# A change to a kernel

A Trainium2 kernel in raw Bass. Each change is traced through the code before it is run; then its result is given, and at the end why.

## The inputs

From the reference program:

~~~python
D_MODEL = 1024
BATCH = 1
SEQ = 512
DEPTH = 1
N_META = 16
GRID_W = 64
MLA_HEADS = 8
MLA_NOPE = 64
MLA_ROPE = 32
MLA_V = 64
MLA_QK = MLA_NOPE + MLA_ROPE
Q_LORA = 384
KV_LORA = 256
NA_HEADS = 8
NA_HEAD_DIM = 64
NA_MAX_ROWS = 8
NA_KW = 16
D_FF = 2816
Q_BLOCK = 128
ROPE_THETA = 10000.0
EPS = 1e-6
MLA_WIDTH = MLA_HEADS * MLA_V
NA_WIDTH = NA_HEADS * NA_HEAD_DIM
IN_SPLITS = (Q_LORA, KV_LORA, MLA_ROPE, NA_WIDTH, NA_WIDTH, NA_WIDTH, D_MODEL, D_MODEL)
IN_WIDTH = Q_LORA + KV_LORA + MLA_ROPE + 3 * NA_WIDTH + 2 * D_MODEL
kernel_name = 'hybrid_mla_natten_macaron_block'
_drawn_inputs = setup_inputs
def setup_inputs(seed: int = 0) -> dict:
    key = jax.random.key(seed)
    ks = jax.random.split(key, 24)
    def dense(k, shape, fan_in):
        return jax.random.normal(k, shape, jnp.float32) * fan_in ** -0.5
    def gain(k, shape):
        return 1.0 + 0.02 * jax.random.normal(k, shape, jnp.float32)
    L = DEPTH
    return {
        'x': jax.random.normal(ks[0], (BATCH, SEQ, D_MODEL), jnp.float32),
        'meta_tokens': jax.random.normal(ks[1], (N_META, D_MODEL), jnp.float32),
        'ffn1_norm': gain(ks[2], (L, D_MODEL)),
        'ffn1_w_gate': dense(ks[3], (L, D_MODEL, D_FF), D_MODEL),
        'ffn1_w_up': dense(ks[4], (L, D_MODEL, D_FF), D_MODEL),
        'ffn1_w_down': dense(ks[5], (L, D_FF, D_MODEL), D_FF),
        'mix_norm': gain(ks[6], (L, D_MODEL)),
        'w_in': dense(ks[7], (L, D_MODEL, IN_WIDTH), D_MODEL),
        'mla_q_a_norm': gain(ks[8], (L, Q_LORA)),
        'mla_w_uq': dense(ks[9], (L, Q_LORA, MLA_HEADS * MLA_QK), Q_LORA),
        'mla_kv_a_norm': gain(ks[10], (L, KV_LORA)),
        'mla_w_ukv': dense(ks[11], (L, KV_LORA, MLA_HEADS * (MLA_NOPE + MLA_V)), KV_LORA),
        'mla_q_head_norm': gain(ks[12], (L, MLA_QK)),
        'mla_k_head_norm': gain(ks[13], (L, MLA_QK)),
        'na_q_head_norm': gain(ks[14], (L, NA_HEAD_DIM)),
        'na_k_head_norm': gain(ks[15], (L, NA_HEAD_DIM)),
        'na_rel_bias': 0.02 * jax.random.normal(ks[16], (L, NA_HEADS, 2 * NA_MAX_ROWS - 1, 2 * NA_KW - 1), jnp.float32),
        'w_branch_a': dense(ks[17], (L, MLA_WIDTH, D_MODEL), MLA_WIDTH),
        'w_branch_b': dense(ks[18], (L, NA_WIDTH, D_MODEL), NA_WIDTH),
        'w_out': dense(ks[19], (L, D_MODEL, D_MODEL), D_MODEL),
        'ffn2_norm': gain(ks[20], (L, D_MODEL)),
        'ffn2_w_gate': dense(ks[21], (L, D_MODEL, D_FF), D_MODEL),
        'ffn2_w_up': dense(ks[22], (L, D_MODEL, D_FF), D_MODEL),
        'ffn2_w_down': dense(ks[23], (L, D_FF, D_MODEL), D_FF),
    }
def setup_inputs(seed=0):
    import zlib
    import numpy as np
    out = dict(_drawn_inputs(seed))
    spreads = {}
    factors = {'ffn1_norm': 6.468,
     'mix_norm': 8.0,
     'mla_q_a_norm': 8.0,
     'mla_kv_a_norm': 8.0,
     'mla_q_head_norm': 8.0,
     'mla_k_head_norm': 8.0,
     'na_q_head_norm': 8.0,
     'na_k_head_norm': 8.0,
     'na_rel_bias': 60.853,
     'ffn2_norm': 20.24}
    for name, (base, spread) in spreads.items():
        noise = np.random.default_rng([zlib.crc32(name.encode()), seed]).standard_normal(out[name].shape)
        drawn = base * np.exp(spread * noise) if base else spread * noise
        out[name] = __import__('jax').numpy.asarray(drawn.astype(out[name].dtype))
    for name, factor in factors.items():
        out[name] = (out[name] * factor).astype(out[name].dtype)
    return out
~~~

## The kernel

This version passes the check below. Parts that the changes do not touch are left out, as marked.

~~~python
from contextlib import ExitStack
import numpy as np
import concourse.bass as bass
from concourse import mybir
F32 = mybir.dt.float32
F32R = mybir.dt.float32r
BF16 = mybir.dt.bfloat16
ALU = mybir.AluOpType
ACT = mybir.ActivationFunctionType
AX = mybir.AxisListType
P = 128
D = 1024
DK = D // P
SEQ = 512
META = 16
T = SEQ + META
HALF = T // 2
FF = 2816
FC = FF // P
EPS = 1e-6
CONSTS = 5
PIECE = 1024
SLOTS = 3
HEADS = 8
PAIRS = HEADS // 2
QK = 96
NOPE = 64
ROPE = 32
HD = 64
QL = 384 // P
KL = 256 // P
ROWS = 8
BLK = 16
NEG = -1e30
G_FFN1, G_MIX, G_FFN2, G_QA, G_KVA, G_NAQ, G_NAK, G_MQ, G_MK = 0, 8, 16, 24, 27, 29, 30, 31, 32
C_FFN1 = 0
C_LAT = C_FFN1 + 3 * FC
C_NA = C_LAT + 6
C_V = C_NA + 3 * PAIRS
C_GATE = C_V + 1
C_OUT = C_GATE + 3 * DK
C_FFN2 = C_OUT + DK
N_PIECES = C_FFN2 + 3 * FC
UP_W = KL * P + QL * 2 * QK
NA_STEP = ("T8p q:0:3 S0 T9p q:3:6 S1 q:6:8 PVp S2 T0 k:0:2 S3 .v T1 k:2:4 S4 T2 k:4:6 S5 T3 k:6:8 S6 T4 "
           "S7 PV0 st v:0:1 T5 v:1:2 S8 T6 v:2:3 .na S9 .nb T7 v:3:5")
M_STEP = ("k0 T8p S0 T9p q0 S1 PVp z0 S2 t0 T0 S3 .v .a0 T1 .b0 S4 .s k1 T2 S5 q1 T3 S6 T4 z1 t1 S7 PV0 T5 .a1 S8 T6 .b1 "
          "S9 T7")
NA_LAST = ("T8p k0 S0 T9p q0 S1 PVp z0 S2 T0 t0 S3 .v .a0 T1 k1 .b0 S4 T2 q1 S5 V0 T3 z1 S6 t1 T4 .a1 S7 V1 PV0 .b1 T5 S8 V2 T6 "
           "S9 T7")
M_LAST = "T8p S0 T9p S1 PVp S2 T0 S3 .v T1 S4 .s T2 S5 T3 S6 T4 S7 PV0 T5 S8 T6 S9 T7"
DRAIN = "T8p T9p PVp"
S_PAIR = {"S0": 0, "S1": 1, "S2": 0, "PVp": 1, "S3": 0, "S4": 1, "S5": 0, "S6": 1, "S7": 0, "PV0": 1,
          "S8": 0, "S9": 1}
T_PAIR, FILL_PAIR = 2, 3
UNITS = 10
PROB = (0, 1, 2, 0, 1, 2, 0, 1, 2, 3)
PROB_USER = ("T6", "T7", "T8p", "T0", "T1", "T2", "T3", "T4", "T5", "T9p")
PARTS = {"v": 5, "q": DK, "k": DK}
NA_KEYS = ((0, 0), (0, 2), (0, 3), (1, 4), (2, 4))
def psum_pair(name):
    return S_PAIR[name] if name in S_PAIR else T_PAIR if name[0] == "T" else FILL_PAIR
class Plan:
    def __init__(self, j, b, step, last):
        self.j, self.b = j, b
        work = [[(n, int(lo or 0), int(hi or 1)) for n, lo, hi in ((x + "::").split(":")[:3] for x in o.split())]
                for o in (step, last, DRAIN)]
        first = [w for w in work[0] if w[0][-1] != "p"]
        self.work = [first, work[0], work[0], work[1], work[2]]
        self.jobs = [[n for n, lo, hi in w if hi == PARTS.get(n, 1) or (lo, hi) == (0, 1) and n not in PARTS]
                     for w in self.work]
        self.jobs = [[n for n in names if n[0] != "."] for names in self.jobs]
    def _count(self, start, i, names, name):
        here = [n for n in self.jobs[i if isinstance(i, int) else 1] if n in names]
        at = here.index(name) if name in here else len([n for n in here if n in names])
        if isinstance(i, int):
            return start + sum(n in names for step in self.jobs[:i] for n in step) + at
        per = sum(n in names for n in self.jobs[1])
        return start + sum(n in names for n in self.jobs[0]) - per + at + per * i
    def job(self, name, i):
        return self._count(self.j, i, {n for w in self.jobs for n in w}, name) + 1
    def prior(self, name, i):
        p = psum_pair(name)
        return self._count(self.b[p], i, {n for w in self.jobs for n in w if psum_pair(n) == p}, name)
    def at(self, name, i):
        return psum_pair(name), self.job(name, i), self.prior(name, i)
    def after(self):
        every = [n for w in self.jobs for n in w]
        return [self.b[p] + sum(psum_pair(n) == p for n in every) for p in range(4)], self.j + len(every)
def ds(start, n=1):
    return slice(start, start + n) if isinstance(start, int) else bass.ds(start, n)
def at_start(i):
    return isinstance(i, int) and i == 0
def block_at(x):
    return (0, META) if x == 0 else (META + P * (x - 1), P)
class Own:
    def __init__(self, eng, semaphore):
        self.eng, self.semaphore = eng, semaphore
        self.base = self.n = self.per = self.i = 0
    def after(self, instruction):
        instruction.then_inc(self.semaphore, 1)
        self.n += 1
        self.eng.wait_ge(self.semaphore, self.base + self.n + (self.per * self.i if self.per else 0))
    def enter(self, per, i):
        self.base, self.n, self.per, self.i = self.base + self.n, 0, per, i
    def leave(self, steps):
        assert self.n == self.per, (self.n, self.per)
        self.base, self.n, self.per = self.base + self.per * steps, 0, 0
def build(nc, weights, up_weights, xT, gains, mats, rope, mask, bias, out):
    n_pieces = weights.shape[0]
    assert n_pieces == N_PIECES
    with ExitStack() as ctx:
        def sb(name, shape, dt=F32):
            return ctx.enter_context(nc.sbuf_tensor(name, shape, dt))
        def sem(name):
            return ctx.enter_context(nc.semaphore(name))
        TILE = 4 * T
        place = [nc.sbuf_base + -nc.sbuf_base % 32]
        def take(size):
            place[0] += size
            return place[0] - size
        def at(name, byte, shape, dt=F32):
            return nc.alloc_sbuf_tensor_at(name, shape, dt, offset=byte)
# ... lines 124 to 159 left out
        MASK_W = sum(P * (b - a) for a, b in (NA_KEYS[1], NA_KEYS[2], NA_KEYS[4]))
# ... lines 161 to 198 left out
        ps = ctx.enter_context(nc.psum_tensor("ps", [P, 8, 512], F32))
# ... lines 200 to 239 left out
        def pair(p):
            return ps[:, 2 * p:2 * p + 2, 0:HALF]
        def two(ap):
            return ap.rearrange("p (a c) -> p a c", a=2)
        dve = Own(nc.vector, dve_own)
        def wait(eng, semaphore, value):
            if not isinstance(value, int) or value > 0:
                eng.wait_ge(semaphore, value)
        def split_hi(c, i, left):
            s = c % SLOTS
            nc.scalar.wait_ge(loaded[s], 16 * (c // SLOTS + 1 + i))
            wait(nc.scalar, jobs, left)
            nc.scalar.activation(w_hi[:, s, :], w_raw[:, s, :], ACT.Copy).then_inc(hi_done, 1)
        def split_lo(c, i):
            s = c % SLOTS
            nc.vector.wait_ge(hi_done, c + 1 + 3 * i)
            nc.vector.tensor_tensor(w_lo[:, s, :], w_raw[:, s, :], w_hi[:, s, :],
                                    ALU.subtract).then_inc(lo_done, 1)
        def weight(c, k, width=P):
            s = c % SLOTS
            return w_hi[:, s, k * width:(k + 1) * width], w_lo[:, s, k * width:(k + 1) * width]
        def three_passes(dst, w, r, first, last, rows=P):
            for n, (x, y) in enumerate(((w[0], r[0]), (w[0], r[1]), (w[1], r[0]))):
                for a in range(2):
                    mm = nc.tensor.matmul(dst[0:rows, a, :], x, y[:, a * HALF:(a + 1) * HALF],
                                          start=first and n == 0, stop=last and n == 2)
            return mm
        def x_tile(k):
            return x_hi[:, k, :], x_lo[:, k, :]
        def act_norm_squares(v, p, job, h_ready):
            for m in range(DK):
                nc.scalar.wait_ge(*h_ready[m])
                if m >= 2:
                    nc.scalar.wait_ge(sq_used, (DK - 1) * v + m - 1)
                nc.scalar.activation(sq[:, m % 2, :], h[:, m, :], ACT.Square).then_inc(sq_ready, 1)
            nc.scalar.wait_ge(jobs, job)
            wait(nc.scalar, rstd_ready, v)
            nc.scalar.activation(two(rms[:]), pair(p), ACT.Sqrt, bias=eps[:, 0:1],
                                 scale=1.0 / D).then_inc(free[p], 1)
        def pe_norm_sums(v, p, prior):
            wait(nc.tensor, free[p], prior)
            for m in range(DK):
                nc.tensor.wait_ge(sq_ready, DK * v + m + 1)
                for a in range(2):
                    mm = nc.tensor.matmul(pair(p)[:, a, :], ones[:], sq[:, m % 2, a * HALF:(a + 1) * HALF],
                                          start=m == 0, stop=m == DK - 1)
                mm.then_inc(jobs if m == DK - 1 else sq_used, 1)
        def act_norm_hi(v):
            for m in range(DK):
                nc.scalar.wait_ge(xs_ready, DK * v + m + 1)
                nc.scalar.activation(x_hi[:, m, :], xs[:, m % 2, :], ACT.Copy).then_inc(x_hi_done, 1)
# ... lines 291 to 303 left out
        DOWN_PAIR = (2, 3, 0, 1, 2, 3, 2, 3)
        def up_prior(b, p, i):
            return b[p] if isinstance(i, int) and i == 0 else b[p] + 2 * i - 1
        def down_prior(b, m, i):
            p = DOWN_PAIR[m]
            if p < 2:
                return b[p] + 2 * i - (1 if isinstance(i, int) and i == FC else 0)
            return b[p] + 3 * i - 3 + (0, 0, 0, 0, 1, 1, 2, 2)[m]
        def up_job(j, which, i):
            return j + 1 + which if isinstance(i, int) and i == 0 else j + 10 * i - 7 + which
        def down_tile_job(j, m, i):
            return j + 10 * i - (7 if isinstance(i, int) and i == FC else 5) + m
        def after_ffn(b, j):
            return [b[0] + 2 * FC, b[1] + 2 * FC, b[2] + 3 * FC, b[3] + 3 * FC], j + 10 * FC
        def pe_ffn(f, v, c, b):
            def up(p, cc, ii, i):
                nc.tensor.wait_ge(lo_done, cc + 1 + 3 * ii)
                wait(nc.tensor, free[p], up_prior(b, p, i))
                for k in range(DK):
                    if isinstance(i, int) and i == 0 and p == 0:
                        nc.tensor.wait_ge(x_split, DK * v + k + 1)
                    mm = three_passes(pair(p), weight(cc, k), x_tile(k), k == 0, k == DK - 1)
                mm.then_inc(jobs, 1)
            def down(cc, ii, i):
                nc.tensor.wait_ge(lo_done, cc + 1 + 3 * ii)
                nc.tensor.wait_ge(hid_split, FC * f + i)
                for m in range(DK):
                    p = DOWN_PAIR[m]
                    wait(nc.tensor, free[p], down_prior(b, m, i))
                    three_passes(pair(p), weight(cc, m), (hid_hi[:], hid_lo[:]), True, True).then_inc(jobs, 1)
            def step(i):
                up(0, c - 1, i, i)
                up(1, c, i, i)
                down(c + 1, i, i)
# ... lines 338 to 344 left out
            def gate(i):
                nc.scalar.wait_ge(jobs, up_job(j, 0, i))
                if not (isinstance(i, int) and i == 0):
                    nc.scalar.wait_ge(free[1], up_prior(b, 1, i - 1) + 1)
                nc.scalar.activation(two(silu[:]), pair(0), ACT.Silu).then_inc(free[0], 1)
            def hidden(i):
                nc.scalar.wait_ge(free[1], up_prior(b, 1, i) + 1)
                if not (isinstance(i, int) and i == 0):
                    nc.scalar.wait_ge(jobs, down_tile_job(j, DK - 1, i))
                nc.scalar.activation(hid_hi[:], hid[:], ACT.Copy).then_inc(hid_hi_done, 1)
            def step(i):
                split_hi(c + 1, i, down_tile_job(j, DK - 1, i - 1) if not (isinstance(i, int) and i == 1)
                         else up_job(j, 1, 0))
                gate(i)
                split_hi(c + 2, i, up_job(j, 0, i))
                if not (isinstance(i, int) and i == FC - 1 and c + 3 * FC >= n_pieces):
                    split_hi(c + 3, i, up_job(j, 1, i))
                hidden(i)
# ... lines 363 to 370 left out
            def up(i):
                nc.vector.wait_ge(jobs, up_job(j, 1, i))
                nc.vector.wait_ge(free[0], up_prior(b, 0, i) + 1)
                wait(nc.vector, hid_split, FC * f + i)
                nc.vector.tensor_tensor(two(hid[:]), pair(1), two(silu[:]), ALU.mult).then_inc(free[1], 1)
            def down(i):
                for m in range(DK):
                    nc.vector.wait_ge(jobs, down_tile_job(j, m, i))
                    nc.vector.scalar_tensor_tensor(two(h[:, m, :]), pair(DOWN_PAIR[m]), 0.5, two(h[:, m, :]),
                                                   ALU.mult, ALU.add).then_inc(free[DOWN_PAIR[m]], 1)
            def step(i):
                split_lo(c + 1, i)
                split_lo(c + 2, i)
                up(i)
                down(i)
                if not (isinstance(i, int) and i == FC - 1 and c + 3 * FC >= n_pieces):
                    split_lo(c + 3, i)
# ... lines 388 to 394 left out
        def pool_ffn(f):
            with nc.gpsimd.Fori(0, FC) as i:
                nc.gpsimd.wait_ge(hid_hi_done, FC * f + 1 + i)
                nc.gpsimd.tensor_tensor(hid_lo[:], hid[:], hid_hi[:], ALU.subtract).then_inc(hid_split, 1)
        def ffn_h_ready(b):
            return [(free[DOWN_PAIR[m]], down_prior(b, m, FC) + 1) for m in range(DK)]
# ... lines 401 to 447 left out
        STAT = 272
        NEXT = C_NA + 3
        def token_values(dst, n, q0, w, lt, first, last):
            for k, (l, m) in enumerate(((lt[0], w[0]), (lt[1], w[0]), (lt[0], w[1]))):
                mm = nc.tensor.matmul(dst, l[:, q0:q0 + n], m, start=first and k == 0, stop=last and k == 2)
            return mm
        def pe_na_part(name, lo, hi, at, c, i):
            p, _, prior = at
            if lo == 0:
# ... lines 457 to 477 left out
            if hi == PARTS[name]:
                mm.then_inc(jobs, 1)
        def act_na_part(name, at, c, i, n, buffers_read):
            p, job, _ = at
            nc.scalar.wait_ge(jobs, job)
            if name == "v":
                nc.scalar.activation(val[:, 1:5, ds(P * n, P)], ps[:, 2 * p, :].rearrange("p (x f) -> p x f", f=P),
                                     ACT.Copy)
                nc.scalar.activation(val[0:META, 0, ds(P * n, P)], ps[0:META, 2 * p + 1, 0:P],
                                     ACT.Copy).then_inc(free[p], 1)
            elif name == "st":
                nc.scalar.activation(q_rms[:, 1:5, :],
                                     ps[:, 2 * p, STAT + 2:STAT + 10].rearrange("p (x e) -> p x e", e=2),
                                     ACT.Sqrt, bias=eps[:, 1:2])
                nc.scalar.activation(q_rms[0:META, 0, :], ps[0:META, 2 * p, STAT:STAT + 2],
                                     ACT.Sqrt, bias=eps[0:META, 1:2])
                nc.scalar.wait_ge(rms_read, 2 + 2 * n)
                nc.scalar.activation(two(rms[:]), pair(p), ACT.Sqrt, bias=eps[:, 0:1],
                                     scale=1.0 / HD).then_inc(free[p], 1)
                return
            else:
                if name == "q" and buffers_read is not None:
                    nc.scalar.wait_ge(*buffers_read)
                dst, g, k = (na_q, G_NAQ, 1) if name == "q" else (na_k, G_NAK, 0)
                nc.scalar.activation(two(dst[:]), pair(p), ACT.Copy, scale=gain[:, g:g + 1])
                nc.scalar.activation(two(sq[:, k, :]), pair(p), ACT.Square).then_inc(free[p], 1)
            split_hi(c + 3, i, job)
        def dve_na_part(name, at, c, i, n):
            p, _, prior = at
            if name != "st":
                split_lo(c + 3, i)
        def half_reciprocal(rows, second, count):
            cols = slice(HALF * second, HALF * (second + 1))
            nc.vector.reciprocal(rstd[rows, cols], rms[rows, cols]).then_inc(rms_read, 1)
            if second:
                nc.vector.wait_ge(rms_read, count)
        def dve_na_key(at, n, second):
            if not second:
                nc.vector.wait_ge(free[at[0]], at[2] + 1)
            half_reciprocal(slice(0, P), second, 2 + 2 * (n + 1))
            if second:
                nc.vector.tensor_tensor(na_k[:], na_k[:], rstd[:], ALU.mult).then_inc(na_k_ready, 1)
                nc.vector.wait_ge(na_k_ready, n + 1)
        def dve_m_key(at, n, e, second):
            if not second:
                nc.vector.wait_ge(free[at[0]], at[2] + 1)
            half_reciprocal(slice(0, QK), second, 2 + 2 * PAIRS + 2 * (2 * n + e + 1))
            if second:
                nc.vector.tensor_tensor(m_k[0:QK, e, :], m_k[0:QK, e, :], rstd[0:QK, :],
                                        ALU.mult).then_inc(m_key_normed, 1)
                nc.vector.wait_ge(m_key_normed, 2 * n + e + 1)
        def pe_m_part(name, at, n):
# ... lines 530 to 565 left out
            mm.then_inc(jobs, 1)
        def act_m_part(name, at, n, buffers_read):
            p, job, _ = at
            kind, e = name[0], int(name[1])
            if kind in "tR":
                return
            nc.scalar.wait_ge(jobs, job)
            if name == "V0":
                nc.scalar.wait_ge(na_sync.q_lo, 3 * PAIRS)
                nc.scalar.activation(val[0:META, 0, :], ps[0:META, 2 * p, :], ACT.Copy)
                nc.scalar.activation(val[:, 1, :], ps[:, 2 * p + 1, :], ACT.Copy).then_inc(free[p], 1)
            elif name == "V1":
                nc.scalar.activation(val[:, 2:4, :], ps[:, 2 * p:2 * p + 2, :], ACT.Copy).then_inc(free[p], 1)
            elif name == "V2":
                nc.scalar.activation(val[:, 4, :], ps[:, 2 * p, :], ACT.Copy).then_inc(free[p], 1)
                split_hi(C_V + 3, 0, job)
            elif kind == "k":
                nc.scalar.wait_ge(*buffers_read)
                nc.scalar.activation(m_k[NOPE:QK, e, :], rot_k[NOPE:QK, :], ACT.Copy)
                nc.scalar.activation(two(m_k[0:NOPE, e, :]), pair(p)[0:NOPE], ACT.Copy,
                                     scale=gain[0:NOPE, G_MK:G_MK + 1])
                nc.scalar.activation(two(sq[0:NOPE, 0, :]), pair(p)[0:NOPE], ACT.Square).then_inc(free[p], 1)
            elif kind == "q":
                nc.scalar.activation(two(m_q[0:QK, e, :]), pair(p)[0:QK], ACT.Copy, scale=gain[0:QK, G_MQ:G_MQ + 1])
                nc.scalar.activation(two(sq[0:QK, 1, :]), pair(p)[0:QK], ACT.Square).then_inc(free[p], 1)
            else:
                nc.scalar.activation(q_rms[:, 1:5, e], ps[:, 2 * p, STAT + 2:STAT + 10:2], ACT.Sqrt, bias=eps[:, 2:3])
                nc.scalar.activation(q_rms[0:META, 0, e:e + 1], ps[0:META, 2 * p, STAT:STAT + 1], ACT.Sqrt,
                                     bias=eps[0:META, 2:3])
                nc.scalar.wait_ge(rms_read, 2 + 2 * (PAIRS + 2 * n + e))
                nc.scalar.activation(two(rms[0:QK, :]), pair(p)[0:QK], ACT.Sqrt, bias=eps[0:QK, 0:1],
                                     scale=1.0 / QK).then_inc(free[p], 1)
        def dve_turn(dst, p, done):
            rows = slice(NOPE, QK)
            nc.vector.tensor_tensor(two(rstd[rows, :]), pair(p)[rows], two(sin[rows, :]), ALU.mult).then_inc(free[p], 1)
            dve.after(nc.vector.tensor_tensor(dst, dst, cos[rows, :], ALU.mult))
            nc.vector.tensor_tensor(dst, dst, rstd[rows, :], ALU.add).then_inc(done, 1)
        def dve_m_part(name, at, n):
            p, job, prior = at
            kind, e = name[0], int(name[1])
            if name == "V2":
                split_lo(C_V + 3, 0)
            elif kind == "t":
                nc.vector.wait_ge(jobs, job)
                dve_turn(m_q[NOPE:QK, e, :], p, m_done)
                nc.vector.wait_ge(m_done, 2 * n + e + 1)
        def act_up_hi(n):
            nc.scalar.wait_ge(up_loaded, 16 * (n + 1))
            nc.scalar.activation(up_hi[:], up_raw[:], ACT.Copy).then_inc(up_hi_done, 1)
        def dve_up_lo(n):
            nc.vector.wait_ge(up_hi_done, n + 1)
            nc.vector.tensor_tensor(up_lo[:], up_raw[:], up_hi[:], ALU.subtract).then_inc(up_split, 1)
        def pool_up_load(n, job):
            if n:
                nc.gpsimd.wait_ge(jobs, job)
            nc.gpsimd.dma_start(up_raw[:], up_weights[n]).then_inc(up_loaded, 16)
        BEGIN = ("q", "k", "v", "st")
        def begin_at(j, b, name):
            k = (*BEGIN, "R0").index(name)
            return k % 4, j + 1 + k, b[k % 4] + k // 4
        def pe_begin(j, b):
            for k, name in enumerate(BEGIN):
                if name == "st":
                    nc.tensor.wait_ge(free[1], b[1] + 1)
                pe_na_part(name, 0, PARTS.get(name, 1), begin_at(j, b, name), C_NA + k, 0)
            pe_m_part("R0", begin_at(j, b, "R0"), 0)
        def act_begin(j, b):
            for k, name in enumerate(BEGIN):
                act_na_part(name, begin_at(j, b, name), C_NA + k, 0, 0, None)
                if name == "q":
                    for t in range(QL + KL):
                        nc.scalar.wait_ge(lat_normed, QL if t < QL else QL + KL)
                        nc.scalar.activation(lat_hi[:, t, :], lat[:, t, :], ACT.Copy).then_inc(lat_hi_done, 1)
            act_up_hi(0)
        def act_rotary_squares(j_stat):
            nc.scalar.wait_ge(jobs, j_stat)
            nc.scalar.activation(sq[NOPE:QK, 0, :], rot_sq[NOPE:QK, :], ACT.Copy)
        def dve_begin(j, b):
            dve_na_part("q", begin_at(j, b, "q"), C_NA, 0, 0)
            for t in range(QL + KL):
                nc.vector.wait_ge(lat_hi_done, t + 1)
                nc.vector.tensor_tensor(lat_lo[:, t, :], lat[:, t, :], lat_hi[:, t, :],
                                        ALU.subtract).then_inc(lat_split, 1)
            for k, name in enumerate(BEGIN[1:], 1):
                dve_na_part(name, begin_at(j, b, name), C_NA + k, 0, 0)
            for second in (False, True):
                dve_na_key(begin_at(j, b, "st"), 0, second)
            dve_up_lo(0)
            p, job, _ = begin_at(j, b, "R0")
# ... lines 655 to 657 left out
        class Sync:
            def __init__(self, name):
                self.q_hi, self.q_lo = sem(f"{name}_split_hi"), sem(f"{name}_split_lo")
                self.bias = sem(f"{name}_exp_bias")
                self.exp = sem(f"{name}_exp")
                self.prob = sem(f"{name}_prob")
                self.p_hi = sem(f"{name}_p_hi")
                self.scale = sem(f"{name}_scale")
        na_sync, m_sync = Sync("na"), Sync("mla")
        def steps(eng, body):
            body(0)
            with eng.Fori(1, PAIRS - 1) as i:
                body(i)
            body(PAIRS - 1)
        def pair_of(i):
            return i if isinstance(i, int) else 1
        def na_width(x):
            a, e = NA_KEYS[x]
            return META + P * (e - a)
        def splits_per_step(mla):
            return 5 if mla else 3
        def scores_at(mla, x, p):
            return pair(p)[0:block_at(x)[1]] if mla else ps[0:block_at(x)[1], 2 * p, 0:na_width(x)]
        def prob_at(mla, u, x):
            n = block_at(x)[1]
            return two(prob[0:n, PROB[u], :]) if mla else prob[0:n, PROB[u], 0:na_width(x)]
        def pe_attention(mla, y, plan):
            def scores(u, i):
                e, x = divmod(u, 5)
                q0, n = block_at(x)
                p = S_PAIR[f"S{u}"]
                wait(nc.tensor, free[p], plan.prior(f"S{u}", i))
                if mla and x == 0:
                    nc.tensor.wait_ge(y.q_lo, 2 + 3 * e + 5 * i)
                elif u == 0:
                    nc.tensor.wait_ge(y.q_lo, 2 + 3 * i)
                if x == 0:
# ... lines 695 to 699 left out
                else:
                    a, z = NA_KEYS[x]
                    parts = [(ps[0:n, 2 * p, 0:META], 0, META)]
                    if x:
                        parts.append((ps[0:n, 2 * p, META:na_width(x)], META + P * a, P * (z - a)))
                for dst, k0, w in parts:
                    for k, (l, r) in enumerate(((qh, kh), (qh, kl), (ql, kh))):
                        mm = nc.tensor.matmul(dst, l[rows, q0:q0 + n], r[rows, k0:k0 + w], start=k == 0, stop=k == 2)
                mm.then_inc(jobs, 1)
            def transposes(name, i, step):
                u = int(name[1])
                x = u % 5
                n, p = block_at(x)[1], T_PAIR
# ... lines 713 to 722 left out
            def values(name, i, step):
                e = 1 if name == "PVp" else 0
                last = "T9p" if e else "T4"
                nc.tensor.wait_ge(free[psum_pair(last)], plan.prior(last, i) + 1)
                wait(nc.tensor, free[1], plan.prior(name, i))
# ... lines 728 to 733 left out
                else:
                    groups = [(2, META, SEQ, [(0, META, SEQ)] + [
                        (1 + a, META + P * lo, P * (hi - lo)) for a, (lo, hi) in enumerate(NA_KEYS[1:])]),
                        (3, 0, META, [(0, 0, META)])]
                for bank, base, _, parts in groups:
                    for k, (a, q0, w) in enumerate(parts):
                        rows = slice(0, META if a == 0 else P)
                        hi, lo = (pm_hi[:].unsqueeze(1), pm_lo[:].unsqueeze(1)) if a == 0 else (p_hi, p_lo)
                        for t, (l, r) in enumerate(((v_hi, hi), (v_hi, lo), (v_lo, hi))):
                            mm = nc.tensor.matmul(ps[0:m, bank, q0 - base:q0 - base + w], l[rows, a, 0:m],
                                                  r[rows, max(a - 1, 0), q0:q0 + w], start=k == 0 and t == 0,
                                                  stop=k == len(parts) - 1 and t == 2)
                mm.then_inc(jobs, 1)
            def step(i):
                for name, lo, hi in plan.work[pair_of(i)]:
                    before = i - 1 if name[-1] == "p" else i
                    if name[0] == ".":
                        continue
                    if name[0] == "S":
                        scores(int(name[1]), i)
                    elif name[0] == "T":
                        transposes(name, i, before)
                    elif name[:2] == "PV":
                        values(name, i, before)
                    elif name in ("v", "q", "k", "st"):
                        pe_na_part(name, lo, hi, plan.at(name, i), NEXT + "qkvs".index(name[0]), i)
                    else:
                        pe_m_part(name, plan.at(name, i), i + 1 if mla else 0)
            steps(nc.tensor, step)
            for name in ("T8p", "T9p"):
                transposes(name, PAIRS, PAIRS - 1)
            values("PVp", PAIRS, PAIRS - 1)
        def split_q_k(mla, e):
            if mla:
                return [(x[0:QK, e, :], m_s[k][0:QK, :], m_s[k + 1][0:QK, :]) for k, x in ((0, m_q), (2, m_k))]
            return [(x[:], na_s[k][:], na_s[k + 1][:]) for k, x in ((0, na_q), (2, na_k))]
        def next_free(mla, y, name, i):
            if not mla:
                return y.q_lo, 3 * i + 2
            return y.q_lo, 5 * i + (5 if name[-1] == "1" else 2)
        def act_attention(mla, y, plan):
            def split(e, i):
                if e:
                    nc.scalar.wait_ge(jobs, plan.job("S4", i))
                elif not at_start(i):
                    nc.scalar.wait_ge(jobs, plan.job("S9", i - 1))
                if mla:
                    nc.scalar.wait_ge(m_key_normed, 2 * i + e + 1)
                    nc.scalar.wait_ge(m_done, 2 * i + e + 1)
                else:
                    nc.scalar.wait_ge(na_k_ready, i + 1)
                for src, hi, _ in split_q_k(mla, e):
                    nc.scalar.activation(hi, src, ACT.Copy).then_inc(y.q_hi, 1)
            def exp(u, i):
                e, x = divmod(u, 5)
                n = block_at(x)[1]
                p = S_PAIR[f"S{u}"]
                nc.scalar.wait_ge(y.bias, UNITS * i + u + 1)
                if mla:
                    prob_free(nc.scalar, plan, u, i)
                    nc.scalar.activation(prob_at(mla, u, x), scores_at(mla, x, p), ACT.Exp,
                                         bias=exp_bias[0:n, u:u + 1], scale=q_scale[0:n, x, e:e + 1],
                                         accum_out=exp_sum[0:n, u:u + 1]).then_inc(free[p], 1)
                else:
                    nc.scalar.activation(prob_at(mla, u, x), prob_at(mla, u, x), ACT.Exp, bias=neg_max[0:n, u:u + 1],
                                         accum_out=exp_sum[0:n, u:u + 1]).then_inc(y.exp, 1)
            def hi_of_transposed(name, i, step):
                u = int(name[1])
                x = u % 5
                (q0, n), p = block_at(x), T_PAIR
                nc.scalar.wait_ge(jobs, plan.job(name, i))
                a, z = (0, 4) if mla else NA_KEYS[x]
                if z > a:
                    nc.scalar.activation(p_hi[:, a:z, q0:q0 + n], blocks(p, z - a, n), ACT.Copy)
                nc.scalar.activation(pm_hi[:, q0:q0 + n], ps[0:META, 2 * p + 1, 0:n],
                                     ACT.Copy).then_inc(y.p_hi, 1)
            def output(name, i, pair_no):
                e = 1 if name == "PVp" else 0
                rows = slice(HD * e, HD * e + HD)
                nc.scalar.wait_ge(jobs, plan.job(name, i))
                t = pair_no + 4 if mla else pair_no
                cuts = ((2, 0, 272), (3, 272, 256)) if mla else ((2, META, SEQ), (3, 0, META))
                for k, (bank, q0, w) in enumerate(cuts):
                    ins = nc.scalar.activation(o[rows, ds(t), q0:q0 + w].rearrange("p a t -> p (a t)"),
                                               ps[rows, bank, 0:w], ACT.Copy)
                ins.then_inc(free[1], 1)
            def step(i):
                split(0, i)
                if mla and not (isinstance(i, int) and i == PAIRS - 1):
                    act_up_hi(i + 1)
                if not mla and isinstance(i, int) and i == PAIRS - 1:
                    nc.scalar.wait_ge(rot_ready, 1)
                    act_rotary_squares(plan.job("st", PAIRS - 2))
                for name, lo, hi in plan.work[pair_of(i)]:
                    before = i - 1 if name[-1] == "p" else i
                    if name == ".v":
                        if not at_start(i):
                            nc.scalar.wait_ge(jobs, plan.job("PVp", i))
                        nc.scalar.activation(v_hi[:], val[:, :, ds(P * i, P)], ACT.Copy).then_inc(y.q_hi, 1)
                    elif name == ".s":
                        split(1, i)
                    elif name[0] == ".":
                        continue
                    elif name[0] == "S":
                        exp(int(name[1]), i)
                    elif name[0] == "T":
                        hi_of_transposed(name, i, before)
                    elif name[:2] == "PV":
                        output(name, i, before)
                    elif name in ("v", "q", "k", "st"):
                        if name == "st" or hi == PARTS[name]:
                            act_na_part(name, plan.at(name, i), NEXT + "qkvs".index(name[0]), i, i + 1,
                                        next_free(mla, y, name, i))
                    else:
                        act_m_part(name, plan.at(name, i), i + 1 if mla else 0, next_free(mla, y, name, i))
            steps(nc.scalar, step)
            hi_of_transposed("T8p", PAIRS, PAIRS - 1)
            hi_of_transposed("T9p", PAIRS, PAIRS - 1)
            output("PVp", PAIRS, PAIRS - 1)
        def prob_free(eng, plan, u, i):
            user = PROB_USER[u]
            if user in ("T6", "T7"):
                if not at_start(i):
                    eng.wait_ge(jobs, plan.job(user, i - 1))
            elif user[-1] != "p" or not at_start(i):
                eng.wait_ge(jobs, plan.job(user, i))
        def blocks(p, count, n):
            return ps[:, 2 * p, 0:P * count].rearrange("p (k q) -> p k q", q=P)[:, :, 0:n]
        def dve_attention(mla, y, plan):
            def split(e, i):
                first = splits_per_step(mla) * i + 3 * e
                for k, (src, hi, lo) in enumerate(split_q_k(mla, e)):
                    nc.vector.wait_ge(y.q_hi, first + k + 1)
                    nc.vector.tensor_tensor(lo, src, hi, ALU.subtract).then_inc(y.q_lo, 1)
            def top(u, i):
                e, x = divmod(u, 5)
                n = block_at(x)[1]
                p = S_PAIR[f"S{u}"]
                nc.vector.wait_ge(jobs, plan.job(f"S{u}", i))
                if mla:
                    dve.after(nc.vector.tensor_reduce(neg_max[0:n, u:u + 1], scores_at(mla, x, p), AX.XY, ALU.max,
                                                      negate=True))
                    nc.vector.tensor_tensor(exp_bias[0:n, u:u + 1], neg_max[0:n, u:u + 1],
                                            q_scale[0:n, x, e:e + 1], ALU.mult).then_inc(y.bias, 1)
                    return
                prob_free(nc.vector, plan, u, i)
                w = na_width(x)
                if x == 0:
                    nc.vector.tensor_scalar(prob[0:n, PROB[u], 0:w], ps[0:n, 2 * p, 0:w], q_scale[0:n, x, e:e + 1],
                                            None, ALU.mult).then_inc(free[p], 1)
                else:
                    if x == 1:
                        nc.vector.wait_ge(bias_ready, 3 * (2 * i + e) + 3)
                    at_bias = (0, 0, META + 2 * P, META + 2 * P, 2 * META + 5 * P)[x]
                    nc.vector.scalar_tensor_tensor(prob[:, PROB[u], 0:w], ps[:, 2 * p, 0:w], q_scale[:, x, e:e + 1],
                                                   na_bias[:, e, at_bias:at_bias + w], ALU.mult,
                                                   ALU.add).then_inc(free[p], 1)
                nc.vector.wait_ge(free[p], plan.prior(f"S{u}", i) + 1)
                nc.vector.tensor_reduce(neg_max[0:n, u:u + 1], prob[0:n, PROB[u], 0:w], AX.X, ALU.max,
                                        negate=True).then_inc(y.bias, 1)
            def normalise(u, i):
                x = u % 5
                n = block_at(x)[1]
                if mla:
                    nc.vector.wait_ge(free[S_PAIR[f"S{u}"]], plan.prior(f"S{u}", i) + 1)
                else:
                    nc.vector.wait_ge(y.exp, UNITS * i + u + 1)
                dve.after(nc.vector.reciprocal(exp_rec[0:n, u:u + 1], exp_sum[0:n, u:u + 1]))
                w = T if mla else na_width(x)
                nc.vector.tensor_scalar(prob[0:n, PROB[u], 0:w], prob[0:n, PROB[u], 0:w], exp_rec[0:n, u:u + 1], None,
                                        ALU.mult).then_inc(y.prob, 1)
            def lo_of_transposed(name, i, step):
                u = int(name[1])
                x = u % 5
                (q0, n), p = block_at(x), T_PAIR
                nc.vector.wait_ge(y.p_hi, UNITS * step + u + 1)
                a, z = (0, 4) if mla else NA_KEYS[x]
                if z > a:
                    nc.vector.tensor_tensor(p_lo[:, a:z, q0:q0 + n], blocks(p, z - a, n),
                                            p_hi[:, a:z, q0:q0 + n], ALU.subtract)
                nc.vector.tensor_tensor(pm_lo[:, q0:q0 + n], ps[0:META, 2 * p + 1, 0:n],
                                        pm_hi[:, q0:q0 + n], ALU.subtract).then_inc(free[p], 1)
            def step(i):
                if not at_start(i):
                    normalise(9, i - 1)
                nc.vector.reciprocal(q_scale[:], q_rms[:]).then_inc(y.scale, 1)
                nc.vector.wait_ge(y.scale, i + 1)
                split(0, i)
                if mla and not (isinstance(i, int) and i == PAIRS - 1):
                    dve_up_lo(i + 1)
                for name, lo, hi in plan.work[pair_of(i)]:
                    before = i - 1 if name[-1] == "p" else i
                    if name[0] == "S":
                        u = int(name[1])
                        top(u, i)
                        if u > 0:
                            normalise(u - 1, i)
                    elif name == ".v":
                        nc.vector.wait_ge(y.q_hi, splits_per_step(mla) * i + 3)
                        nc.vector.tensor_tensor(v_lo[:], val[:, :, ds(P * i, P)], v_hi[:],
                                                ALU.subtract).then_inc(y.q_lo, 1)
                    elif name == ".s":
                        split(1, i)
                    elif name in (".na", ".nb"):
                        dve_na_key(plan.at("st", i), i + 1, name == ".nb")
                    elif name[0] == ".":
                        dve_m_key(plan.at("z" + name[2], i), i + 1 if mla else 0, int(name[2]), name[1] == "b")
                    elif name[0] == "T":
                        lo_of_transposed(name, i, before)
                    elif name[:2] == "PV":
                        continue
                    elif name in ("v", "q", "k", "st"):
                        if name == "st" or hi == PARTS[name]:
                            dve_na_part(name, plan.at(name, i), NEXT + "qkvs".index(name[0]), i, i + 1)
                    else:
                        dve_m_part(name, plan.at(name, i), i + 1 if mla else 0)
            per = 2 * UNITS + 2 if mla else UNITS
            dve.enter(per - 1, 0)
            step(0)
            dve.leave(1)
            with nc.vector.Fori(1, PAIRS - 1) as i:
                dve.enter(per, i - 1)
                step(i)
            dve.leave(PAIRS - 2)
            step(PAIRS - 1)
            normalise(9, PAIRS - 1)
            lo_of_transposed("T8p", PAIRS, PAIRS - 1)
            lo_of_transposed("T9p", PAIRS, PAIRS - 1)
        def pool_na_bias():
            def head(e, i):
                for r in range(ROWS):
                    if not (at_start(i) and e == 0):
                        if r == 0:
                            nc.gpsimd.wait_ge(bias_ready, 3 * (2 * i + e))
                    src = bias[ds(2 * i + e), :, :, (ROWS - 1 - r) * BLK:(2 * ROWS - 1 - r) * BLK]
                    nc.gpsimd.dma_start(raw_bias[BLK * r:BLK * (r + 1), :].rearrange("p (a k) -> p a k", a=3),
                                        src.rearrange("h c a k -> (h c) a k")).then_inc(bias_loaded, 16)
                if not at_start(i):
                    nc.gpsimd.wait_ge(na_sync.bias, UNITS * (i - 1) + 5 * e + 5)
                nc.gpsimd.wait_ge(bias_loaded, 16 * ROWS * (2 * i + e + 1))
                m0, b0 = 0, META
                for lo, hi in ((1, 3), (0, 3), (0, 2)):
                    w = P * (hi - lo)
                    nc.gpsimd.tensor_tensor(na_bias[:, e, b0:b0 + w], raw_bias[:, P * lo:P * hi],
                                            na_mask[:, m0:m0 + w], ALU.add).then_inc(bias_ready, 1)
                    m0, b0 = m0 + w, b0 + w + META
            def step(i):
                head(0, i)
                head(1, i)
# ... lines 983 to 1047 left out
        def act_out(j, b):
            for m in range(DK - 1):
                split_hi(C_OUT + 3 + m, 0, j + 1 + m)
        def dve_out(j, b):
            for m in range(DK):
                nc.vector.wait_ge(jobs, j + 1 + m)
                nc.vector.tensor_tensor(two(h[:, m, :]), pair(m % 4), two(h[:, m, :]), ALU.add).then_inc(free[m % 4], 1)
                split_lo(C_OUT + 3 + m, 0)
        def more(b, *n):
            return [x + y for x, y in zip(b, n)]
        b1, j1 = [0, 0, 1, 0], 1
        b2, j2 = after_ffn(b1, j1)
        b_lat, j_lat = more(b2, 0, 0, 1, 0), j2 + 1
        b_na, j_na = more(b_lat, 2, 2, 2, 2), j_lat + 8
        na_plan = Plan(j_na + 5, more(b_na, 2, 1, 1, 1), NA_STEP, NA_LAST)
        b_mla, j_mla = na_plan.after()
        m_plan = Plan(j_mla, b_mla, M_STEP, M_LAST)
        b_mrg, j_mrg = m_plan.after()
        b_out, j_out = more(b_mrg, DK, DK, DK, DK), j_mrg + 4 * DK
# ... lines 1067 to 1071 left out
            def load_piece(c, i=0):
                s = c % SLOTS
                wait(sp, lo_done, c - 2 + 3 * i)
                sp.dma_start(w_raw[:, s, :], weights[ds(c + 3 * i)].rearrange("a p e -> (a p) e")).then_inc(loaded[s], 16)
# ... lines 1076 to 1094 left out
        def _(pe):
            pe.wait_ge(const_ready, 4)
            pe_norm_sums(0, 2, 0)
            pe_ffn(0, 0, C_FFN1, b1)
            pe_norm_sums(1, 2, b2[2])
            pe.wait_ge(load_c, 16 * CONSTS)
# ... lines 1101 to 1109 left out
        def _(act):
# ... lines 1111 to 1114 left out
            act_norm_hi(0)
            act_ffn(C_FFN1, b1, j1, 0)
            split_hi(C_LAT + 1, 0, down_tile_job(j1, DK - 1, FC - 1))
            act_norm_squares(1, 2, j2 + 1, ffn_h_ready(b1))
            split_hi(C_LAT + 2, 0, down_tile_job(j1, DK - 1, FC))
            act_norm_hi(1)
# ... lines 1121 to 1131 left out
        def _(eng):
# ... lines 1133 to 1138 left out
            dve_norm(0, 2, 0, G_FFN1)
            dve_ffn(C_FFN1, b1, j1, 0)
            split_lo(C_LAT + 1, 0)
            split_lo(C_LAT + 2, 0)
# ... lines 1143 to 1153 left out
        def _(pool):
            pool.memset(val[:, 0, :], 0.0).then_inc(pool_ready, 1)
            pool.memset(na_bias[:], 0.0).then_inc(pool_ready, 1)
            pool.memset(q_rms[:], 1.0).then_inc(pool_ready, 1)
            pool_up_load(0, 0)
            pool_ffn(0)
            pool_na_bias()
            for n in range(1, PAIRS):
                pool_up_load(n, na_plan.job("q1", PAIRS - 1) if n == 1 else m_plan.job("q1", n - 2))
            pool_ffn(1)
def token_order():
    real = np.arange(SEQ).reshape(8, 4, 16).transpose(1, 0, 2).reshape(-1)
    return real
def column_pieces(w):
    n = w.shape[1] // P
    return w.reshape(DK, P, n, P).transpose(2, 1, 0, 3).reshape(n, P, PIECE)
def ffn_pieces(gate, up, down):
    g, u, d = column_pieces(gate), column_pieces(up), down.reshape(FC, P, D)
    order = [g[0], u[0]]
    for i in range(1, FC):
        order += [g[i], u[i], d[i - 1]]
    return order + [d[FC - 1]]
def up_pieces(a):
    uk = a["mla_w_ukv"][0].reshape(KL, P, PAIRS, 2, 2, NOPE)[:, :, :, :, 0]
    uq = a["mla_w_uq"][0].reshape(QL, P, PAIRS, 2 * QK)
    return np.ascontiguousarray(np.concatenate([
        uk.transpose(2, 1, 0, 3, 4).reshape(PAIRS, P, -1), uq.transpose(2, 1, 0, 3).reshape(PAIRS, P, -1)], 2))
def mixer_pieces(a):
    w = a["w_in"][0]
    lat, na, gates = w[:, :640], w[:, 672:2208], w[:, 2208:]
    rot = np.zeros((D, P), np.float32)
    rot[:, NOPE:QK] = w[:, 640:672]
    pieces = [column_pieces(rot), column_pieces(lat)]
    q, k, v = (column_pieces(na[:, 512 * n:512 * n + 512]) for n in range(3))
    pieces.append(np.stack([q, k, v], 1).reshape(-1, P, PIECE))
    ukv = a["mla_w_ukv"][0].reshape(KL, P, HEADS, 2, NOPE)
# ... lines 1190 to 1195 left out
def gain_columns(a):
    whole = [a[n][0].reshape(-1, P) for n in ("ffn1_norm", "mix_norm", "ffn2_norm", "mla_q_a_norm", "mla_kv_a_norm")]
    heads = [np.tile(a[n][0], 2)[None] for n in ("na_q_head_norm", "na_k_head_norm")]
    heads += [np.concatenate([a[n][0], np.zeros(P - QK, np.float32)])[None] for n in ("mla_q_head_norm", "mla_k_head_norm")]
    return np.ascontiguousarray(np.concatenate(whole + heads).T)
def constant_matrices():
    m = np.zeros((P, 3, P), np.float32)
    m[:, 0] = np.eye(P)
    m[:HD, 1, :HD] = m[HD:, 1, HD:] = 1
    for r in range(ROPE // 2):
        m[NOPE + ROPE // 2 + r, 2, NOPE + r] = -1
        m[NOPE + r, 2, NOPE + ROPE // 2 + r] = 1
    return m
def rotary_tables(real):
    pos = np.concatenate([np.arange(META), META + real]).astype(np.float32)
    half = ROPE // 2
    inv = np.float32(10000.0) ** (-np.arange(half, dtype=np.float32) / half)
    angle = inv[:, None] * pos[None]
    return np.stack([np.tile(f(angle), (2, 1)) for f in (np.cos, np.sin)]).astype(np.float32)
# ... lines 1215 to 1217 left out
        lo, hi = NA_KEYS[x]
# ... lines 1219 to 1225 left out
def bias_diagonals(rel):
    heads, rows, reach = rel.shape
    g = np.zeros((heads, BLK, rows, 3 * BLK), np.float32)
    for c in range(BLK):
        g[:, c, :, c + 1:c + 1 + reach] = rel
    return np.ascontiguousarray(g.reshape(heads, BLK, rows, 3, BLK).transpose(0, 1, 3, 2, 4)).reshape(
        heads, BLK, 3, rows * BLK)
def kernel(**inputs):
# ... lines 1234 to 1250 left out
    args = [nc.dram_tensor(n, v.shape, mybir.dt.from_np(v.dtype), kind="ExternalInput").ap()
            for n, v in arrays.items()]
    outT = nc.dram_tensor("outT", (DK, P, SEQ), F32, kind="ExternalOutput").ap()
# ... lines 1254 to 1259 left out
~~~

## The check

Each version is built for the chip and then run in the instruction-level simulator with its race detector on. The run must end, and the outputs must be finite and agree with the reference within bounds. A version can fail by a data race, a semaphore race, a deadlock, NaN or inf, wrong values, a read of memory that it has not written, or a refusal by the build. The simulator fills memory that was never written with NaN and refuses most reads of bytes that still belong to an earlier tile.

## Change 1, to the kernel above

~~~diff
--- before.py
+++ after.py
@@ -42,13 +42,13 @@
 C_FFN2 = C_OUT + DK
 N_PIECES = C_FFN2 + 3 * FC
 UP_W = KL * P + QL * 2 * QK
-NA_STEP = ("T8p q:0:3 S0 T9p q:3:6 S1 q:6:8 PVp S2 T0 k:0:2 S3 .v T1 k:2:4 S4 T2 k:4:6 S5 T3 k:6:8 S6 T4 "
-           "S7 PV0 st v:0:1 T5 v:1:2 S8 T6 v:2:3 .na S9 .nb T7 v:3:5")
-M_STEP = ("k0 T8p S0 T9p q0 S1 PVp z0 S2 t0 T0 S3 .v .a0 T1 .b0 S4 .s k1 T2 S5 q1 T3 S6 T4 z1 t1 S7 PV0 T5 .a1 S8 T6 .b1 "
-          "S9 T7")
-NA_LAST = ("T8p k0 S0 T9p q0 S1 PVp z0 S2 T0 t0 S3 .v .a0 T1 k1 .b0 S4 T2 q1 S5 V0 T3 z1 S6 t1 T4 .a1 S7 V1 PV0 .b1 T5 S8 V2 T6 "
-           "S9 T7")
-M_LAST = "T8p S0 T9p S1 PVp S2 T0 S3 .v T1 S4 .s T2 S5 T3 S6 T4 S7 PV0 T5 S8 T6 S9 T7"
+NA_STEP = ("T8p q:0:3 S0 T9p q:3:6 S1 PVp q:6:8 S2 T0 .vs .q k:0:2 S3 T1 k:2:4 S4 T2 k:4:6 S5 T3 k:6:8 S6 T4 .k "
+           "S7 PV0 st v:0:1 T5 .st v:1:2 S8 T6 v:2:3 .na S9 T7 v:3:5 .nb .v")
+M_STEP = ("T8p k0 S0 T9p .k0 q0 S1 PVp .q0 z0 S2 .z0 t0 T0 .t0 S3 .vs .a0 T1 .b0 S4 .s T2 k1 S5 T3 .k1 q1 S6 T4 .q1 z1 S7 .z1 t1 "
+          "PV0 T5 .t1 .a1 S8 T6 .b1 S9 T7")
+NA_LAST = ("T8p k0 S0 T9p .k0 q0 S1 PVp .q0 z0 S2 .z0 t0 T0 .t0 .vs k1 S3 T1 .k1 .a0 q1 S4 T2 .q1 .b0 z1 S5 .z1 t1 T3 .t1 V0 S6 T4 .V0 .a1 V1 S7 "
+           "PV0 .V1 T5 .b1 V2 S8 T6 .V2 S9 T7")
+M_LAST = "T8p S0 T9p S1 PVp S2 T0 S3 .vs T1 S4 .s T2 S5 T3 S6 T4 S7 PV0 T5 S8 T6 S9 T7"
 DRAIN = "T8p T9p PVp"
 S_PAIR = {"S0": 0, "S1": 1, "S2": 0, "PVp": 1, "S3": 0, "S4": 1, "S5": 0, "S6": 1, "S7": 0, "PV0": 1,
           "S8": 0, "S9": 1}
@@ -826,26 +826,25 @@
                     act_rotary_squares(plan.job("st", PAIRS - 2))
                 for name, lo, hi in plan.work[pair_of(i)]:
                     before = i - 1 if name[-1] == "p" else i
-                    if name == ".v":
+                    if name == ".vs":
                         if not at_start(i):
                             nc.scalar.wait_ge(jobs, plan.job("PVp", i))
                         nc.scalar.activation(v_hi[:], val[:, :, ds(P * i, P)], ACT.Copy).then_inc(y.q_hi, 1)
                     elif name == ".s":
                         split(1, i)
+                    elif name[0:2] in (".a", ".b", ".n"):
+                        continue
+                    elif name in (".q", ".k", ".st", ".v"):
+                        act_na_part(name[1:], plan.at(name[1:], i), NEXT + "qkvs".index(name[1]), i, i + 1,
+                                    next_free(mla, y, name, i))
                     elif name[0] == ".":
-                        continue
+                        act_m_part(name[1:], plan.at(name[1:], i), i + 1 if mla else 0, next_free(mla, y, name, i))
                     elif name[0] == "S":
                         exp(int(name[1]), i)
                     elif name[0] == "T":
                         hi_of_transposed(name, i, before)
                     elif name[:2] == "PV":
                         output(name, i, before)
-                    elif name in ("v", "q", "k", "st"):
-                        if name == "st" or hi == PARTS[name]:
-                            act_na_part(name, plan.at(name, i), NEXT + "qkvs".index(name[0]), i, i + 1,
-                                        next_free(mla, y, name, i))
-                    else:
-                        act_m_part(name, plan.at(name, i), i + 1 if mla else 0, next_free(mla, y, name, i))
             steps(nc.scalar, step)
             hi_of_transposed("T8p", PAIRS, PAIRS - 1)
             hi_of_transposed("T9p", PAIRS, PAIRS - 1)
@@ -928,7 +927,7 @@
                         top(u, i)
                         if u > 0:
                             normalise(u - 1, i)
-                    elif name == ".v":
+                    elif name == ".vs":
                         nc.vector.wait_ge(y.q_hi, splits_per_step(mla) * i + 3)
                         nc.vector.tensor_tensor(v_lo[:], val[:, :, ds(P * i, P)], v_hi[:],
                                                 ALU.subtract).then_inc(y.q_lo, 1)
@@ -936,17 +935,16 @@
                         split(1, i)
                     elif name in (".na", ".nb"):
                         dve_na_key(plan.at("st", i), i + 1, name == ".nb")
+                    elif name[:2] in (".a", ".b"):
+                        dve_m_key(plan.at("z" + name[2], i), i + 1 if mla else 0, int(name[2]), name[1] == "b")
+                    elif name in (".q", ".k", ".st", ".v"):
+                        dve_na_part(name[1:], plan.at(name[1:], i), NEXT + "qkvs".index(name[1]), i, i + 1)
                     elif name[0] == ".":
-                        dve_m_key(plan.at("z" + name[2], i), i + 1 if mla else 0, int(name[2]), name[1] == "b")
+                        dve_m_part(name[1:], plan.at(name[1:], i), i + 1 if mla else 0)
                     elif name[0] == "T":
                         lo_of_transposed(name, i, before)
                     elif name[:2] == "PV":
                         continue
-                    elif name in ("v", "q", "k", "st"):
-                        if name == "st" or hi == PARTS[name]:
-                            dve_na_part(name, plan.at(name, i), NEXT + "qkvs".index(name[0]), i, i + 1)
-                    else:
-                        dve_m_part(name, plan.at(name, i), i + 1 if mla else 0)
             per = 2 * UNITS + 2 if mla else UNITS
             dve.enter(per - 1, 0)
             step(0)
~~~

### Trace

1. The diff, hunk by hunk.
 - Hunk 1 rewrites `NA_STEP`, `M_STEP`, `NA_LAST` and `M_LAST`. `.v` becomes `.vs`, and dotted tokens such as `.q`, `.k`, `.st`, `.v`, `.k0`, `.z0`, `.t0`, `.V0` are added. PVp and `q:6:8` swap, and `M_STEP` moves `k0` and `k1`. It touches the order on PE, ACT and DVE, `jobs`, `free[0..3]`, and PSUM pair 3 (banks 6 and 7) as the fill pair.
 - Hunk 2 (ACT): evacuations run at the dotted token instead of at the PE token.
 - Hunk 3 (DVE): `.v` is renamed `.vs`.
 - Hunk 4 (DVE): `dve_na_part` and `dve_m_part` run at the dotted token.

2. Token dispatch. `self.jobs` keeps only names with `n[0] != "."`, so no new token counts as a job. On PE, `if name[0] == ".": continue` skips them all. On ACT, `.vs` is tested first, `.s` next, then `.a/.b/.n` are skipped. `.st` is not equal to `.s`, so it reaches `act_na_part("st", ...)` with `"qkvs".index("s")` = 3. `.t0` reaches `act_m_part`, which returns for kind `t`. `.q1` gives `next_free` the last character "1", as before. On DVE, `.na/.nb` and `.a/.b` are caught ahead of the general branches. Every name resolves; dispatch closes.

3. Does the PVp and `q:6:8` swap break counting? `prior` and `job` are computed from `self.jobs`, which come from the same strings. Pair 1 still sees S1, PVp, S4, S6, PV0, S9; pair 3 sees q, k, st, v. The numbers follow the order, so this closes.

4. Probability slots. `PROB` reuses slot 0 for S0, S3, S6; S3 needs T0, S4 needs T1, S5 needs T2, S6 needs T3, S7 needs T4, S8 needs T5. In all four strings each of those transposes precedes its S token. T1 follows S2, where DVE runs `normalise(1)`; T7 follows S8, where `normalise(7)` runs. No cycle arises there.

5. `rstd` and `rms`. `dve_turn` uses `rstd[64:96]` as scratch, and `half_reciprocal` writes it. Could `.t1` fall between `.a0` and `.b0`? In `NA_LAST`, the order is `.t0`, `.a0`, `.b0`, `.z1`, `.t1`, `.a1`, `.b1`; in `M_STEP` the same order holds. `.z1` on ACT waits on `rms_read` for `2 + 2*(PAIRS + 2n + 1)`, which `.b0` supplies earlier on DVE. No overlap.

6. `na_q` reuse. `.q` waits `y.q_lo >= 3i + 2`; the split supplies two increments per step before it. `.k` follows on the same ACT stream. That holds.

7. Fill pair in the MLA strings: does each PE job find its predecessor's evacuation reachable? In `M_STEP`, PE `q0` needs ACT `.k0`, which sits behind S0 and T9p; both are issued by PE before `q0`. `z0` needs `.q0`, behind PVp, issued before `z0`. `t0` needs `.z0`, behind S2. `k1` needs DVE `.t0`, behind T0. `q1` needs `.k1` behind T3, and `z1` needs `.q1` behind T4; `t1` needs `.z1` behind S7. In `NA_LAST`, `V0` needs `.t1` behind T3, `V1` needs `.V0` behind T4, `V2` needs `.V1`, behind PV0. Each token ahead of the dotted one is also ahead on PE, so these move forward.

8. The same test for `NA_STEP`, step 0. The jobs in order are S0, S1, q, S2, T0, S3, T1, S4, T2, S5, T3, k, S6, T4, S7, PV0, st, T5, S8, T6, S9, T7, v. Hence `job("st", 0)` = j+17 and `job("T5", 0)` = j+18. In pair 3 the priors are q: b, k: b+1, st: b+2, v: b+3.
 - k: `T0 .vs .q k:0:2`. ACT reaches `.q` after T0, which PE issues before k. It closes.
 - st: `T4 .k S7 PV0 st`. ACT reaches `.k` after T4, ahead of st on PE. It closes too.
 - v: `PV0 st v:0:1 T5 .st v:1:2`. The first part of v stands before T5, while the evacuation of st stands after T5.

9. Is that last order a cycle? PE at `v:0:1` enters `pe_na_part` with `p, _, prior = at` and `if lo == 0:`. The body of that branch is left out. `prior` is b+3 for v, and the evident use is a wait on `free[3]` before the first write into the pair. The third increment of `free[3]` comes only from the Sqrt of `rms` in `act_na_part("st")`:
 `nc.scalar.activation(two(rms[:]), pair(p), ACT.Sqrt, ...).then_inc(free[p], 1)`.
 DVE does nothing for st except `dve_na_key`, which waits on that value.

10. ACT's stream after PV0 is `output("PV0")`, then T5, then `.st`. `hi_of_transposed("T5")` starts with `nc.scalar.wait_ge(jobs, plan.job("T5", i))`, that is j+18. `jobs` stands at j+17 after st. The `v` job increments only with its last part, and T5 is after `v:0:1` in PE's program. So PE waits for `free[3]` = b+3, which ACT gives after T5, while ACT waits for j+18, which PE gives after `v:0:1`. DVE at T5 waits `y.p_hi` from ACT and cannot break the loop. Before the change ACT ran st at the `st` token, ahead of T5, so the wait was reachable.

11. Could an engine pass its own wait? The Trainium skill's architecture page says each engine has its own instruction stream and that engines synchronize only through semaphores; an in-stream wait holds what follows. TensorE's pull-ahead concerns LDWEIGHTS only, by the TensorE page, and not the T5 transposes. Slack in the counts does not help either: b+3 needs exactly q, k and st evacuated.

12. The step-end order `v:3:5 .nb .v` is sound: next step's `q:0:3` needs `.v`, which waits the v job, already issued. `M_LAST` only renames a token.

13. Weighing. The stall in step 0 of the neighbourhood attention is certain on every schedule if the hidden `lo == 0` branch holds the `free[3]` wait. Were it absent, v would overwrite st's banks while ACT reads them, a race instead. The presence of `prior` in that function makes the wait much likelier. The forecast is that PE and ACT wait on each other at `v:0:1` and T5, and the run never ends.

Verdict before the run: it deadlocks (chance of passing: 4 in 100).

### Result

The version deadlocked.

~~~text
DeadlockException: Deadlock detected!
simulate(): machine quiescent with 18 timeline(s) still parked — deadlock:
  core 0 I-1510: parked on SemWait { wait: SyncWait { sync_type: semaphore, id: 118, ant_name: Some("psum_free3"), wait_mode: sem_ge_imm, wait_value: Some(72), wait_reg: None }, receive_overhead_ns: 12 }
  core 0 I-4798: parked on SemWait { wait: SyncWait { sync_type: semaphore, id: 114, ant_name: Some("pe_jobs"), wait_mode: sem_ge_imm, wait_value: Some(253), wait_reg: None }, receive_overhead_ns: 8 }
  core 0 I-6152: parked on SemWait { wait: SyncWait { sync_type: semaphore, id: 157, ant_name: Some("na_p_hi"), wait_mode: sem_ge_imm, wait_value: Some(6), wait_reg: None }, receive_overhead_ns: 7 }
[cut]
~~~

## Trying a fix

Steps 9 and 10 name it: `psum_free3` 72 is the prior of v (69 + 3), `pe_jobs` 253 is T5 (235 + 18), and `na_p_hi` 6 is DVE at T5. The message is cut after these. `v:0:1` must follow `.st`.

~~~diff
--- before.py
+++ after.py
@@ -44,5 +44,5 @@
 UP_W = KL * P + QL * 2 * QK
 NA_STEP = ("T8p q:0:3 S0 T9p q:3:6 S1 PVp q:6:8 S2 T0 .vs .q k:0:2 S3 T1 k:2:4 S4 T2 k:4:6 S5 T3 k:6:8 S6 T4 .k "
-           "S7 PV0 st v:0:1 T5 .st v:1:2 S8 T6 v:2:3 .na S9 T7 v:3:5 .nb .v")
+           "S7 PV0 st T5 .st v:0:1 v:1:2 S8 T6 v:2:3 .na S9 T7 v:3:5 .nb .v")
 M_STEP = ("T8p k0 S0 T9p .k0 q0 S1 PVp .q0 z0 S2 .z0 t0 T0 .t0 S3 .vs .a0 T1 .b0 S4 .s T2 k1 S5 T3 .k1 q1 S6 T4 .q1 z1 S7 .z1 t1 "
           "PV0 T5 .t1 .a1 S8 T6 .b1 S9 T7")
~~~

PE now issues T5 before `v:0:1`, so ACT passes T5, reaches `.st` and supplies the 72nd increment. `v:0:1` is not a job, so every job number and prior stays. The other fill jobs have their evacuations behind tokens that PE issues earlier, in all four strings. A later race hidden by the stall remains possible, but the buffers of q, k, z and t keep their waits. Chance of passing: 88 in 100.

The patched version passed the check.

The run confirms the cure in the simulator; the patched version was not run on a chip. No order is added beyond what the cycle demands. PE gives up working on `v:0:1` between `st` and T5; the rest of the change stands. The printed strings show no second place to mend.

## Why change 1 failed

The deciding rule is in the code: PE's claim on the fill pair must not precede a job that ACT needs before it reaches the evacuation PE is waiting for. It follows from in-order streams and from the per-pair count in `prior`. Before the change the lines were protected because ACT evacuated `st` at the `st` token itself, ahead of T5.

A chip would hang too: per the Trainium skill's architecture and hang pages, engines run their own streams, synchronized by semaphores, and unsatisfiable waits hang.

The trace in hindsight. The trace's forecast was right. Steps 8 to 10 decided it, and with b = 69 and j = 235 their b+3 and j+18 are the values in the message.

Step 9 rested on the left-out `lo == 0` branch of `pe_na_part`; the parked wait on `psum_free3` bears out that PE waits there. DVE waits for the same value in `dve_na_key`, but only later in its stream. That settles the doubt in step 13 and removes its alternative of a race. Step 10's claim about DVE is confirmed by the wait on `na_p_hi`.

The fill-pair orders of `M_STEP` and `NA_LAST`, and the string `M_LAST`, which has no fill jobs, stand unchanged in the patched version, which agrees with step 7. The step-end order of step 12 stands unchanged too.

To carry over. When evacuation of a shared PSUM pair is moved later in one engine's order, check that the producing engine's next claim on that pair does not stand ahead of a job that the evacuating engine must wait for before reaching the moved evacuation.
